# A change to a kernel

A Trainium2 kernel in raw Bass. Each change is traced through the code before it is run; then its result is given, and at the end why.

## The inputs

From the reference program:

~~~python
D_MODEL = 1024
BATCH = 1
SEQ = 256
DEPTH = 2
DEC_BATCH = 8
DEC_SEQ = 1
PAST_LEN = 2048
PAGE_SIZE = 128
F32 = jnp.float32
EPS = 1e-6
CHUNK = 128
N_EVEN = (DEPTH + 1) // 2
N_ODD = DEPTH // 2
D_FF = 2816
SSD_D_INNER = 2 * D_MODEL
SSD_HEAD_DIM = 64
SSD_HEADS = SSD_D_INNER // SSD_HEAD_DIM
SSD_GROUPS = 4
SSD_D_STATE = 128
SSD_CONV = 4
SSD_CONV_CH = SSD_D_INNER + 2 * SSD_GROUPS * SSD_D_STATE
RET_HEADS = 4
RET_QK = D_MODEL
RET_V = 2 * D_MODEL
RET_DK = RET_QK // RET_HEADS
RET_DV = RET_V // RET_HEADS
ROPE_BASE = 10000.0
AB_SIZES = (SSD_D_INNER, SSD_CONV_CH, SSD_HEADS, RET_QK, RET_QK, RET_V, RET_V)
IN_AB = sum(AB_SIZES)
M_HEADS = 4
M_QK = D_MODEL // 2
M_V = D_MODEL
M_DK = M_QK // M_HEADS
M_DV = M_V // M_HEADS
C_SIZES = (M_QK, M_QK, M_V, M_HEADS, M_HEADS, M_V)
IN_C = sum(C_SIZES)
MEM_LEN = 256
X_HEADS = 4
X_HEAD_DIM = D_MODEL // X_HEADS
kernel_name = 'hybrid_ssd_retention_mlstm_macaron_step'
~~~

The reference program's inputs, by name, type and shape:

~~~text
x_prompt: float32 [1, 256, 1024]
x_sample: float32 [8, 1, 1024]
cache_mem_k: float32 [2, 8, 256, 4, 256]
cache_mem_v: float32 [2, 8, 256, 4, 256]
state_conv: float32 [1, 8, 3, 3072]
state_ssm: float32 [1, 8, 32, 64, 128]
state_ret: float32 [1, 8, 4, 256, 512]
state_mlstm_c: float32 [1, 8, 4, 128, 256]
state_mlstm_n: float32 [1, 8, 4, 128]
state_mlstm_m: float32 [1, 8, 4]
mem_prompt: float32 [1, 256, 1024]
norm_ffn1: float32 [2, 1024]
w_ffn1_in: float32 [2, 1024, 5632]
w_ffn1_out: float32 [2, 2816, 1024]
norm_mix: float32 [2, 1024]
w_in_ab: float32 [1, 1024, 11296]
ssd_conv_w: float32 [1, 4, 3072]
ssd_conv_b: float32 [1, 3072]
ssd_dt_bias: float32 [1, 32]
ssd_a_log: float32 [1, 32]
ssd_d: float32 [1, 32]
ssd_norm: float32 [1, 2048]
w_out_ab: float32 [1, 4096, 1024]
w_in_c: float32 [1, 1024, 3080]
mlstm_i_bias: float32 [1, 4]
mlstm_f_bias: float32 [1, 4]
mlstm_norm: float32 [1, 1024]
w_out_c: float32 [1, 1024, 1024]
norm_xattn: float32 [2, 1024]
norm_mem: float32 [2, 1024]
w_xq: float32 [2, 1024, 1024]
w_xkv: float32 [2, 1024, 2048]
w_xo: float32 [2, 1024, 1024]
norm_ffn2: float32 [2, 1024]
w_ffn2_in: float32 [2, 1024, 5632]
w_ffn2_out: float32 [2, 2816, 1024]
norm_final: float32 [1024]
~~~

## The kernel

This version passes the check below. Parts that the changes do not touch are left out, as marked.

~~~python
from contextlib import ExitStack
import numpy as np
import concourse.bass as bass
from concourse import mybir
F32 = mybir.dt.float32
F32R = mybir.dt.float32r
ALU = mybir.AluOpType
ACT = mybir.ActivationFunctionType
AX = mybir.AxisListType.X
P = 128
D = 1024
KD = D // P
NP = 256
NS = 8
T = NP + NS
# ... lines 16 to 21 left out
CT = CONV_CH // P
RH, RDK, RDV = 4, 256, 512
# ... lines 24 to 28 left out
def build(nc, A, O):
    with ExitStack() as ctx:
# ... lines 31 to 33 left out
        def place(name, shape, dt=F32, at=None):
            n = int(np.prod(shape[1:])) * 4
            if at is None:
                at = top[0]
                top[0] += (n + 31) // 32 * 32
            return nc.alloc_sbuf_tensor_at(name, shape, dt, offset=at)
# ... lines 40 to 46 left out
        ident = place("ident", [P, P])
# ... lines 48 to 52 left out
        rstd4 = place("rstd4", [P, 4, T], at=tab_at)
        dtab_at = top[0]
        dtab = place("dtab", [P, RH, NP])
        tail = place("tail", [P, 2 * RH])
        cols = place("cols", [P, 64])
# ... lines 58 to 63 stand in the diff
        ms = place("ms", [P, T])
        rstdm_at = top[0]
        rstdm = place("rstdm", [P, 1, T])
        xt = place("xt", [P, 3, T])
        gate_at = top[0]
# ... lines 69 to 72 left out
        REG = top[0]
        psum = ctx.enter_context(nc.psum_tensor("psum", [P, 8, 512], F32))
# ... lines 75 to 108 left out
        def link(eng, which, ins):
            count[which] += 1
            ins.then_inc(order[which], 1)
            eng.wait_ge(order[which], count[which])
# ... lines 113 to 142 left out
        class Linear(Stage):
            def __init__(S, W, n, kt, tiles, parts, rhs, ready=None, act=None, dve=None, cpu=1, cols=T, turned=False, per=0, kwise=None, pool=None, hooks=None, early=False, ahead=None, straight=False, mid=None, kready=None, late=False):
                S.W, S.n, S.kt, S.tiles, S.parts, S.rhs = W, n, kt, tiles, parts, rhs
                S.ready, S.eact, S.edve, S.cpu, S.cols, S.turned, S.per = ready, act, dve, cpu, cols, turned, per
# ... lines 147 to 181 left out
            def pe(S, e):
                if S.ready:
                    S.ready(e)
                def mul(i, r):
                    c, half, par = S.c0 + r, r % S.cpu, (S.use0 + r // S.cpu) % 2
# ... lines 187 to 307 left out
        def residual(W, n, kt, tiles, parts, rhs, scale, gcol, ready=None, cpu=1, hooks=None, by_token=False, kwise=None, final=None, kready=None):
# ... lines 309 to 330 left out
            def dve(e, l, par, use):
                ps = psum[:, 2 * par:2 * par + tiles, 0:T]
                xs = x[:, l * tiles:(l + 1) * tiles, :]
                if by_token:
                    part = ht[:, par:par + 1, :]
                    link(e, "dve", e.scalar_tensor_tensor(out=part, in0=ps, scalar=scale, in1=rstd1[:, :, :], op0=ALU.mult, op1=ALU.mult))
                    e.tensor_tensor(xs, xs, part, ALU.add).then_inc(bank_free, 1)
                else:
                    e.scalar_tensor_tensor(out=xs, in0=ps, scalar=scale, in1=xs, op0=ALU.mult, op1=ALU.add).then_inc(bank_free, 1)
# ... lines 340 to 344 left out
            def pool(S, e):
                e.wait_ge(bank_free, u0 + 2)
                e.memset(acc[:, :, :], 0.0).then_inc(acc_done, 1)
                def add(i, r):
# ... lines 349 to 359 left out
                    e.tensor_tensor(acc[:, at, :], acc[:, at, :], sq[:, at, :], ALU.add).then_inc(acc_done, 1)
# ... lines 361 to 524 left out
        class Head(Stage):
            n0, a0 = tot["tp"], tot["app"]
            def sp(S, e):
                src = A["x_prompt"].rearrange("o (b p) d -> p (o b) d", p=P)
                for half in range(2):
                    c = slice(half * 512, (half + 1) * 512)
                    e.dma_start(xtok[:, :, c], src[:, :, c]).then_inc(x_in[half], 16)
            def pool(S, e):
                e.memset(cols[:, 62:63], 1.0).then_inc(chunk_done, SLOTS)
                e.memset(cols[:, 63:64], 1.0).then_inc(bank_free, 2)
                e.memset(cols[:, 60:61], 1.0).then_inc(h_ready, 2)
# ... lines 536 to 545 left out
                e.dma_start(tail[:, :], A["c_tail"]).then_inc(consts, 16)
            def pe(S, e):
                e.wait_ge(ident_in, 16)
                e.wait_ge(xs_in, 32)
                e.transpose(psum[:, 6, 0:16], p1[0:16, :], ident[0:16, 0:16]).then_inc(tp_done, 1)
# ... lines 551 to 570 left out
            def act(S, e):
                e.dma_start(ident[:, :], A["c_ident"]).then_inc(ident_in, 16)
# ... lines 573 to 576 left out
                half = KD * P
# ... lines 578 to 589 left out
                nc.scalar.activation(whi[:, 0, 0:half], raw[:, 0, 0:half], ACT.Copy).then_inc(first_half, 1)
                e.wait_ge(tpa, 3)
                S.high(e, 4)
                nc.scalar.activation(whi[:, 0, half:2 * half], raw[:, 0, half:2 * half], ACT.Copy).then_inc(hi_done, 1)
# ... lines 594 to 603 left out
                nc.scalar.activation(rtok[0:NS, 2:3], rtok[0:NS, 2:3], ACT.Sqrt, scale=1.0 / D, bias=cols[0:NS, 61:62]).then_inc(tok, 1)
            def dve(S, e):
                half = KD * P
# ... lines 607 to 616 left out
                e.tensor_tensor(wlo[:, 0, 0:half], raw[:, 0, 0:half], whi[:, 0, 0:half].bitcast(F32), ALU.subtract).then_inc(first_half, 1)
# ... lines 618 to 630 left out
        class HeadSpread(Stage):
            def pe(S, e):
# ... lines 633 to 635 left out
                e.matmul(psum[:, SSB, NP:T], rtok[0:NS, 2:3].to_broadcast([NS, P]), ident[0:NS, 0:NS], start=True, stop=True).then_inc(tok, 1)
# ... lines 637 to 741 left out
        SB = 5
# ... lines 743 to 748 left out
        def mixer_ab():
            W = A["w_in_ab"][0]
            R0, R1 = REG, REG + CT * T * 4
# ... lines 752 to 803 left out
            def conv_taps(e, l, par):
                e.wait_ge(conv_own, l + 1)
                n = 0
                for j in (2, 1, 0):
                    for q in range(2):
# ... lines 809 to 813 left out
                        e.scalar_tensor_tensor(out=a, in0=(sg, ht)[par][:, q, 0:NP - d], scalar=w_conv(j, l, q),
                                               in1=a, op0=ALU.mult, op1=ALU.add).then_inc(conv_seq, 1)
            def conv_dve(e, l, par, use):
# ... lines 817 to 820 left out
                nc.vector.memset(cols[:, 59:60], 0.0).then_inc(bank_free, 1)
# ... lines 822 to 835 left out
            class TurnX(Stage):
                def __init__(S, l):
                    S.l = l
                def pe(S, e):
# ... lines 840 to 842 left out
                    for q in range(4):
                        c = (q % 2) * 256 + (q // 2) * P
                        m = e.transpose(psum[:, 4, c:c + P], xbc[:, 2 * S.l + q // 2, (q % 2) * P:(q % 2 + 1) * P], ident[:, :])
# ... lines 846 to 857 left out
            class SmallNumbers(Stage):
# ... lines 859 to 865 left out
                def dve(S, e):
                    e.wait_ge(d_in, 1)
                    e.tensor_copy(cols[0:32, 40:44:2], psum[0:32, 5, 0:2])
                    e.tensor_copy(cols[:, 0:16], psum[:, 5, 2:18]).then_inc(d_in, 1)
                    e.wait_ge(d_in, 2)
            class Select(Stage):
# ... lines 872 to 877 stand in the diff
                def dve(S, e):
                    e.wait_ge(consts, CONSTS)
                    link(e, "dve", e.tensor_tensor(rot[:, :, :], rot[:, :, :], rstd1[:, :, :].to_broadcast([P, 4, T]), ALU.mult))
            L_xbc = after_norm(W, 12, by_cols(W, 2048), straight=True, act=conv_act, dve=conv_dve,
# ... lines 882 to 884 left out
            def dt_dve(e, l, par, use):
                link(e, "dve", e.tensor_tensor(rw[:, 1, :], psum[0:32, 2 * par, 0:T], rstd1[0:32, 0, :], ALU.mult))
                e.tensor_scalar(rw[:, 0, :], rw[:, 1, :], cols[0:32, 40:41], None, ALU.add).then_inc(bank_free, 1)
# ... lines 888 to 895 left out
            class ConvEnd(Stage):
                def dve(S, e):
# ... lines 898 to 900 left out
                    for j in range(3):
                        w = g2[:, j * CT:(j + 1) * CT].unsqueeze(2).to_broadcast([P, CT, NS])
                        link(e, "dve", e.tensor_tensor(jh[:, :, :], hist[:, :, j:24:3], w, ALU.mult))
                        e.tensor_tensor(v, v, jh[:, :, :], ALU.add).then_inc(conv_seq, 1)
# ... lines 905 to 917 left out
            class Rows(Stage):
# ... lines 919 to 922 left out
                def dve(S, e):
# ... lines 924 to 927 left out
                    link(e, "dve", e.scalar_tensor_tensor(out=rw[:, 2, :], in0=rw[:, 0, :], scalar=0.0, in1=rw[:, 1, :],
                                                          op0=ALU.max, op1=ALU.add))
                    e.wait_ge(exp_a, 1)
                    link(e, "dve", e.tensor_scalar(rw[:, 3, :], rw[:, 2, :], cols[0:32, 41:42], None, ALU.mult))
                    e.wait_ge(ones_set, 1)
                    for b in range(2):
                        s = slice(b * P, (b + 1) * P)
                        link(e, "dve", e.tensor_tensor_scan(rw[:, 4, s], ones[0:32, :], rw[:, 3, s], 0.0, ALU.mult, ALU.add))
                    c = lambda j: cols[0:32, j:j + 1]
                    link(e, "dve", e.tensor_scalar(rw[:, 5, 0:P], rw[:, 4, 0:P], rw[:, 4, P - 1:P], None, ALU.subtract))
                    link(e, "dve", e.tensor_tensor(c(43), rw[:, 4, P - 1:P], rw[:, 4, NP - 1:NP], ALU.add))
                    link(e, "dve", e.tensor_scalar(rw[:, 6, 0:P], rw[:, 4, 0:P], c(43), None, ALU.subtract))
                    e.tensor_scalar(rw[:, 6, P:NP], rw[:, 4, P:NP], rw[:, 4, NP - 1:NP], None, ALU.subtract).then_inc(ncs_done, 1)
                    e.wait_ge(w_done, 2)
                    link(e, "dve", e.tensor_tensor(rw[:, 6, 0:NP], rw[:, 6, 0:NP], rw[:, 2, 0:NP], ALU.mult))
                    e.tensor_copy(rw[:, 5, P:P + NS], rw[:, 2, NP:T]).then_inc(rows_done, 1)
                def act(S, e):
                    e.wait_ge(d_in, 2)
                    nc.scalar.activation(cols[0:32, 41:42], cols[0:32, 42:43], ACT.Exp).then_inc(exp_a, 1)
                    e.wait_ge(abs_done, 1)
                    link(e, "act", nc.scalar.activation(rw[:, 1, :], rw[:, 1, :], ACT.Exp, scale=-1.0))
# ... lines 949 to 952 left out
            def rotary(dst, c, get):
                def dve(e, l, par, use):
# ... lines 955 to 960 left out
                    go(e.tensor_tensor(dst[:, bass.ds(l * 2 + 1, 1), :], ht[:, 0:1, :], sg[:, 1:2, :], ALU.add))
# ... lines 962 to 1147 left out
            def ssd_out_pair(e, j):
# ... lines 1149 to 1152 left out
                e.scalar_tensor_tensor(out=v, in0=v, scalar=dcol[:, j:j + 1], in1=psum[:, 6 + j % 2, 0:NP], op0=ALU.mult,
                                       op1=ALU.add).then_inc(y_out_, 1)
# ... lines 1155 to 1175 left out
            qkb = place("qkb", [P, RH, NS], at=R2 + 39296)
# ... lines 1177 to 1205 left out
            qk_made = sem_of("ret_qk_made")
            st_view = lambda t, u: t[0, u // 2].rearrange("(j two) d n -> (two d) j n", two=2)[:, 8 * (u % 2):8 * (u % 2) + 8, :]
            class SampleStart(Stage):
                def dve(S, e):
# ... lines 1210 to 1214 left out
                    e.tensor_tensor(qks[:, :, :], qf[:, :, NP:T], kf[:, :, NP:T], ALU.mult).then_inc(qk_made, 1)
            class SSDSample(Stage):
# ... lines 1217 to 1256 left out
                def update(S, e, u):
# ... lines 1258 to 1260 left out
                    for j in range(8):
                        v, n = hb[:, u % 4, j, :], (j // 4) * P
                        ins = e.scalar_tensor_tensor(out=v, in0=psum[:, 5 - u % 2, n:n + P], scalar=xdt[:, 8 * (u % 2) + j, b:b + 1],
                                                     in1=v, op0=ALU.mult, op1=ALU.add)
                    ins.then_inc(h_new, 1)
                    e.wait_ge(h_new, u + 1)
                    for j in range(8):
# ... lines 1268 to 1270 left out
                        e.tensor_tensor_reduce(jk[:, j % 4, :], hb[:, u % 4, j, :], psum[:, 5 - u % 2, c:c + P],
                                               1.0, 0.0, ALU.mult, ALU.add, ysm[:, 8 * (u % 2) + j, b:b + 1]).then_inc(hy_done, 1)
# ... lines 1273 to 1341 left out
            vsx = place("vsx", [40, 2048], F32R, at=R0 + 16 * T * 4)
            sb = place("sb", [P, SB, 2, 512], at=R2 + 16896)
            buf = s_buf
            sdec = sem_of("ret_decayed")
            vb_done = sem_of("ret_vb")
            s_new = sem_of("ret_s_new")
            s_used = sem_of("ret_s_used")
            qk_sum = sem_of("ret_qk_sum")
# ... lines 1350 to 1362 stand in the diff
                      Rows40(vf[:, 8:16, :], vsx[:, 1024:2048], 8, 6, at_least(rows_lo, tot["rows"]))]
            v_rows_ready = tot["rows"]
            def v_row(e, i):
                if i >= 2:
                    e.wait_ge(s_new, i - 1)
                b, h = item(i)
                spread40(e, psum[:, 6 + i % 2, :], b, vsx[:, h * 512:(h + 1) * 512]).then_inc(vb_done, 1)
            class RetLoad(Stage):
                def pool(S, e):
                    e.wait_ge(ro_done, 2 * RH)
                    e.wait_ge(rS_done, 2 * RH)
# ... lines 1374 to 1377 left out
            class RetStart(Stage):
                def pe(S, e):
                    e.wait_ge(qk_made, 1)
                    e.wait_ge(hy_done, 8 * (2 * NS - 1))
                    for d in range(2):
                        m = e.matmul(psum[:, 5, QC:QC + 32], ones[:, :], qks[:, d:8:2, :], start=d == 0, stop=d == 1)
                    m.then_inc(qk_sum, 1)
                    e.wait_ge(rows_lo, v_rows_ready)
                def dve(S, e):
                    link(e, "dve", e.memset(qm[:, :, :, :], 0.0))
# ... lines 1388 to 1394 stand in the diff
            def set_q(e, h):
                e.tensor_copy(qm[:, h % 2, :, 0:64:9], qs[:, 2 * h:2 * h + 2, :]).then_inc(q_set, 1)
            class RetItem(Stage):
                def __init__(S, i):
                    S.i = i
                def pool(S, e):
                    j = S.i + SB
                    if j < N_RET:
                        e.wait_ge(s_out[buf(j)], 16 * (j // SB))
                        load_s(e, j)
                def pe(S, e):
                    i = S.i
                    b, h = item(i)
                    v_row(e, i)
                    if i == 0:
# ... lines 1410 to 1421 stand in the diff
                    e.dma_start(sv(O[9], i), sb[:, buf(i), :, :]).then_inc(s_out[buf(i)], 16)
                def act(S, e):
                    i = S.i
                    if i >= 2:
                        S.keep(e, i - 2)
                    e.wait_ge(s_used, i + 1)
                    v = sb[:, buf(i), :, :]
                    nc.scalar.activation(v, v, ACT.Copy, scale=gam[item(i)[1]]).then_inc(sdec, 1)
                def update(S, e, i):
# ... lines 1431 to 1433 left out
                    for d in range(2):
                        v = sb[:, buf(i), d, :]
                        ins = e.scalar_tensor_tensor(out=v, in0=psum[:, 6 + i % 2, :], scalar=ks[:, 2 * h + d, b:b + 1], in1=v,
                                                     op0=ALU.mult, op1=ALU.add)
# ... lines 1438 to 1445 left out
            yl = place("yl", [P, 16, T], F32R, at=R0)
            y = xbc[:, 0:16, :]
            def gated_late(dst, stash, q0, final, ready=None):
# ... lines 1449 to 1453 left out
                def mul(e, l, par):
                    e.wait_ge(gate_ready, l + (q0 + 1))
                    d = dst[:, 2 * l:2 * l + 2, 0:NP]
                    ins = e.tensor_tensor(d, d, (sg, ht)[par][:, :, 0:NP], ALU.mult)
                    if l == final - 1:
                        ins.then_inc(y_gated, 1)
                    else:
                        link(e, "dve", ins)
# ... lines 1462 to 1476 left out
            class SSDOut(Stage):
                def dve(S, e):
# ... lines 1479 to 1481 left out
                    link(e, "dve", e.tensor_tensor(v, v, dcol[:, :].unsqueeze(2).to_broadcast([P, 16, NS]), ALU.mult))
                    link(e, "dve", e.tensor_tensor(v, v, ysm[:, :, :], ALU.add))
# ... lines 1484 to 1507 left out
            ag, dg, g_last = gated_late(vf, gs, qg, 8, ready=at_least(ro_out, 2 * RH))
            rss = place("rss", [P, RH, NS], at=R2 + 38272)
            rstd_r = place("rstd_r", [P, RH, NP], at=dtab_at)
            class RetCopy(Stage):
                def __init__(S, h):
                    S.h = h
# ... lines 1514 to 1520 stand in the diff
            heads = lambda a: a.rearrange("p (h t) b -> p h t b", h=RH)
            sqs = sq[:, 0, 0:P].rearrange("p (t b) -> p t b", b=NS)
            class RetOut(Stage):
                def __init__(S):
                    S.grp = tot["grp"]
                def pe(S, e):
                    e.wait_ge(rr_copied, RH)
# ... lines 1528 to 1535 stand in the diff
                def dve(S, e):
                    e.wait_ge(rr_turned, 1)
                    e.wait_ge(ret_tail, 1)
                    for q in range(2):
                        v = heads(r8)[:, q:RH:2, :, :]
                        ins = e.tensor_tensor(v, v, psum[:, 4 + 2 * q, 0:P].rearrange("p (h t b) -> p h t b", h=RH, b=NS)[:, q:RH:2, :, :], ALU.add)
# ... lines 1542 to 1547 left out
            class RetSplit(Stage):
                def pe(S, e):
                    e.wait_ge(ret_tail, 3)
                    for t in range(4):
                        m = e.matmul(psum[:, 4, 0:RH * NS], ones[:, :], heads(sqs)[:, :, t, :], start=t == 0, stop=t == 3)
                    m.then_inc(ret_tail, 1)
                def dve(S, e):
                    e.wait_ge(ret_tail, 4)
                    e.tensor_scalar(rss[:, :, :], psum[:, 4, 0:RH * NS].rearrange("p (h b) -> p h b", h=RH), 1.0 / RDV, EPS, ALU.mult, ALU.add).then_inc(ret_tail, 1)
                    e.wait_ge(gate_ready, qg + 8)
                    link(e, "dve", e.tensor_tensor(r8, r8, gs[:, :, :], ALU.mult))
                    e.wait_ge(ret_tail, 6)
                    link(e, "dve", e.reciprocal(rss[:, :, :], rss[:, :, :]))
                    e.tensor_tensor(heads(r8), heads(r8), rss[:, :, :].unsqueeze(2).to_broadcast([P, RH, 4, NS]), ALU.mult).then_inc(ret_tail, 1)
# ... lines 1562 to 1568 left out
            t4 = lambda G: slice(4 * G, 4 * G + 4)
# ... lines 1570 to 1587 left out
            for h in range(RH - 1):
                ret_at[slot(NS * h + NS - 1) + 1].insert(0, RetCopy(h))
            ret_at[slot(N_RET - 1)].extend([RetCopy(RH - 1), RetLast()])
# ... lines 1591 to 1611 left out
            steps_over.extend([(cb_done, 4), (cb_ready, 4), (bc_done, 32), (bc_free, 32), (e_diag, 16), (e_done, 32), (att_ready, 32),
                               (y_done, 32), (y_out_, 16), (dte_done, 1), (dte_ready, 1), (xw_ready, 16), (st_done, 16), (st_out, 4),
                               (dec_done, 2 * NS), (bcb_done, 2 * NS), (h_new, 2 * NS), (hy_done, 16 * NS), (ssd_out, 1), (rs_done, RH),
                               (ra_ready, RH), (ro_done, 2 * RH), (ro_out, 2 * RH), (rS_done, 2 * RH), (rS_out, 2 * RH),
                               (sdec, NS * RH), (vb_done, NS * RH), (s_new, NS * RH), (s_used, NS * RH), (rr_copied, RH), (q_set, RH),
                               (qk_made, 2), (qk_sum, 1), (y_gated, 2)])
            Wo = A["w_out_ab"][0]
            def one_half(half):
# ... lines 1620 to 1625 left out
            def add_y(e, l, par, use):
                xs = x[:, l:l + 1, :]
                e.tensor_tensor(xs, xs, psum[:, 2 * par:2 * par + 1, 0:T], ALU.add).then_inc(bank_free, 1)
# ... lines 1629 to 1673 left out
        def cross(layer):
# ... lines 1675 to 1839 left out
            class Scores(Stage):
# ... lines 1841 to 1854 left out
                def dve(S, e):
                    for u in (2 * S.h, 2 * S.h + 1):
                        e.wait_ge(X["score"], 8 * lc + u + 1)
                        link(e, "dve", e.tensor_reduce(B.st[:, 0, u:u + 1], psum[:, 4 + u % 2, 0:MEM], AX, ALU.max))
# ... lines 1859 to 1864 left out
            class Divide(Stage):
                def __init__(S, h0):
                    S.h0 = h0
                def dve(S, e):
                    u0 = 2 * S.h0
                    e.wait_ge(X["exp"], 8 * lc + u0 + 4)
                    link(e, "dve", e.reciprocal(B.st[:, 3, u0:u0 + 4], B.st[:, 2, u0:u0 + 4]))
# ... lines 1872 to 1903 left out
            LV = Linear(W, 4, KD, 2, by_cols(W, D), (B.mh, B.ml), dve=v_out, cols=256, turned=True, early=True, late=True,
# ... lines 1905 to 1922 left out
        def mixer_c():
            W = A["w_in_c"][0]
            R = REG
            NB = 9
# ... lines 1927 to 1935 left out
            ee = place("cee", [P, 4, 384], at=R + 54560)
            qk = place("cqk", [P, 2, 384], at=R + 60704)
            den = place("cden", [P, 4, NP], at=R + 63776)
            vsr = place("cvs", [40, 1024], F32R, at=R + 67872)
# ... lines 1940 to 1945 stand in the diff
            fib = place("cfib", [P, 4, 24], at=small + 64)
            ki = place("cki", [P, 4, NS], at=small + 448)
            nT = place("cnT", [P, NS, 4], at=small + 576)
            qn = place("cqn", [P, 2, NS, 4], at=small + 704)
            dn = place("cdn", [P, NS, 4], at=small + 960)
            qkb = place("cqkb", [P, NS, 4], at=small + 1088)
# ... lines 1952 to 1954 left out
            cb = place("ccb", [P, NB, 2, 256], at=small + 2080)
# ... lines 1956 to 1958 left out
            names = ("abs", "ln", "rows", "wl", "srow", "sexp", "fi", "bgd", "qk", "qkm", "bc", "ebc", "gap", "exp", "att", "den",
                     "rden", "num", "hh", "st", "stc", "n_new", "qn", "dns", "vb", "dec", "cnew", "cused", "kt", "vt", "qm", "tail", "nt")
# ... lines 1961 to 1971 left out
            moved = [16 * len([p for p in range(PAIRS) if p % NB == j]) for j in range(NB)]
            cview = lambda t, p: t[0, 2 * (p % 4):2 * (p % 4) + 2, p // 4].rearrange("b d e -> d b e")
            def load_c(e, p):
                e.dma_start(cb[:, p % NB, :, :], cview(A["state_mlstm_c"], p)).then_inc(cin[p % NB], 16)
            class Load(Stage):
                def pool(S, e):
                    region_free(e)
                    with nc.allow_non_contiguous_dma(reason="a few numbers, one on each partition"):
                        e.dma_start(cols[0:4, 44:45], A["mlstm_i_bias"].rearrange("l h -> h l")).then_inc(mtok2, 16)
                        e.dma_start(cols[0:4, 45:46], A["mlstm_f_bias"].rearrange("l h -> h l")).then_inc(mtok2, 16)
# ... lines 1982 to 1984 left out
                    for p in range(NB):
                        load_c(e, p)
                    e.memset(vtm[:, :, :, 256:257], 1.0)
                    on(e.memset(qm[:, :, :], 0.0), "qm")
# ... lines 1989 to 1994 left out
            def gates(e, l, par, use):
                e.wait_ge(mtok2, 48)
                e.tensor_tensor(gr[0:4, 2, :], psum[0:4, 2 * par, 0:T], rstd1[0:4, 0, :], ALU.mult)
                link(e, "dve", e.tensor_tensor(gr[0:4, 3, :], psum[64:68, 2 * par, 0:T], rstd1[64:68, 0, :], ALU.mult))
                e.tensor_scalar(gr[:, 0, :], gr[:, 2, :], cols[0:4, 44:45], None, ALU.add)
                e.tensor_scalar(gr[:, 1, :], gr[:, 3, :], cols[0:4, 45:46], None, ALU.add).then_inc(bank_free, 1)
            class PromptGates(Stage):
                def dve(S, e):
                    go = lambda ins: link(e, "dve", ins)
# ... lines 2004 to 2007 left out
                    c = slice(0, NP)
                    go(e.tensor_tensor_scan(gr[:, 4, 0:P], ones[0:4, :], gr[:, 3, 0:P], 0.0, ALU.mult, ALU.add))
                    go(e.tensor_tensor_scan(gr[:, 4, P:NP], ones[0:4, :], gr[:, 3, P:NP], gr[:, 4, P - 1:P], ALU.mult, ALU.add))
# ... lines 2011 to 2014 left out
                    on(e.tensor_scalar(cols[0:4, 46:47], gr[:, 7, NP - 1:NP], -1.0, None, ALU.mult), "rows")
                def act(S, e):
                    need(e, "abs", 1)
                    link(e, "act", nc.scalar.activation(gr[:, 2, :], gr[:, 2, :], ACT.Exp, scale=-1.0))
# ... lines 2019 to 2021 left out
            class SampleGates(Stage):
                def dve(S, e):
                    go = lambda ins: link(e, "dve", ins)
                    go(e.tensor_tensor(sm[:, 1, :], gr[:, 3, NP:T], sm[:, 0, :], ALU.add))
# ... lines 2026 to 2032 left out
                def pool(S, e):
                    need(e, "srow", 1)
                    with nc.allow_non_contiguous_dma(reason="the stabilisers: 36 numbers"):
                        store(e, "pool", O[14].rearrange("l o h -> (l h) o"), cols[0:4, 46:47])
                        store(e, "pool", O[15][0].rearrange("b h -> h b"), sm[:, 2, :])
            class SampleFactors(Stage):
                def pe(S, e):
                    need(e, "sexp", 1)
                    for h in range(MH):
                        m = e.matmul(psum[:, 4, h * 24:(h + 1) * 24], ident[0:4, h:h + 1].to_broadcast([4, P]), sm[:, 3:6, :].rearrange("h q b -> h (q b)"), start=True, stop=True)
                    on(m, "fi")
                def act(S, e):
                    need(e, "fi", 1)
                    on(nc.scalar.activation(fib[:, :, :], psum[:, 4, 0:96].rearrange("p (h q) -> p h q", h=4), ACT.Copy), "bgd")
            class MaskQ(Stage):
# ... lines 2048 to 2053 stand in the diff
                    S.h = h
                def pe(S, e):
                    h = S.h
                    if h == 0:
                        need(e, "bgd", 1)
# ... lines 2059 to 2066 left out
                    for j in range(2):
                        m = e.matmul(psum[:, 7, j * NP:(j + 1) * NP], ident[0:4, h:h + 1].to_broadcast([4, P]), gr[:, 6 + j, 0:NP], start=True, stop=True)
                    on(m, "bc")
                def dve(S, e):
# ... lines 2071 to 2075 left out
                    e.tensor_scalar(ee[:, h, 0:NP], psum[:, 7, 0:NP], gcs[:, 0, h:h + 1], 0.0, ALU.add, ALU.min)
                    on(e.tensor_scalar(ee[:, h, NP:384], psum[:, 7, P:NP], gcs[:, 1, h:h + 1], 0.0, ALU.add, ALU.min), "gap")
# ... lines 2078 to 2091 left out
            class TurnK(Stage):
                def __init__(S, j):
                    S.j = j
                def pe(S, e):
                    if S.j:
                        need(e, "kt", S.j)
                    for i in range(4):
                        m = e.transpose(psum[:, 6, (i % 2) * 256 + (i // 2) * P:(i % 2) * 256 + (i // 2 + 1) * P],
                                        k[:, 2 * S.j + i // 2, (i % 2) * P:(i % 2 + 1) * P], ident[:, :])
# ... lines 2101 to 2109 left out
            class SampleN(Stage):
                def dve(S, e):
                    go = lambda ins: link(e, "dve", ins)
# ... lines 2113 to 2118 left out
                    on(e.tensor_tensor(nT[:, :, :], nT[:, :, :], by_b(ki[:, :, :]), ALU.add), "n_new")
                    need(e, "n_new", 1)
                    on(e.tensor_tensor(qn[:, 0, :, :], nT[:, :, :], by_b(q[:, :, NP:T]), ALU.mult), "qn")
            class SampleSums(Stage):
# ... lines 2123 to 2126 left out
                def dve(S, e):
                    go = lambda ins: link(e, "dve", ins)
                    need(e, "dns", 1)
                    d = psum[:, 4, 0:32].rearrange("p (b h) -> p b h", b=NS)
                    e.tensor_copy(qkb[:, :, :], psum[:, 4, 32:64].rearrange("p (b h) -> p b h", b=NS))
# ... lines 2132 to 2145 left out
            class TurnV(Stage):
                def __init__(S, h):
                    S.h = h
                def pe(S, e):
# ... lines 2150 to 2156 left out
                    for i in range(4):
                        m = e.transpose(psum[:, 7, (i % 2) * 256 + (i // 2) * P:(i % 2) * 256 + (i // 2 + 1) * P],
                                        v[:, 2 * h + i // 2, (i % 2) * P:(i % 2 + 1) * P], ident[:, :])
                    on(m, "num")
                def act(S, e):
                    h = S.h
                    need(e, "num", 2 * h + 1)
                    if h == 0:
                        need(e, "qm", 1)
                    on(nc.scalar.activation(vtm[:, :, h, 0:256], psum[:, 7, :].rearrange("p (b n) -> p b n", b=2), ACT.Copy), "vt")
            class RowsV(Stage):
# ... lines 2168 to 2171 left out
                def pe(S, e):
# ... lines 2173 to 2175 left out
                    for i in range(2):
                        e.transpose(psum[0:40, 6, i * P:(i + 1) * P], v[:, 2 * h + i, T - 40:T], ident[:, :])
                        m = e.transpose(psum[0:NS, 6, i * P:(i + 1) * P], v[:, 2 * h + i, NP:T], ident[:, :])
# ... lines 2179 to 2186 left out
            class Values(Stage):
                def __init__(S, h, before):
                    S.h, S.before = h, before
                def pe(S, e):
# ... lines 2191 to 2196 left out
                    for i in range(2):
                        c = slice(i * P, (i + 1) * P)
# ... lines 2199 to 2202 left out
                def dve(S, e):
                    h = S.h
                    go = lambda ins: link(e, "dve", ins)
# ... lines 2206 to 2215 left out
            class State(Stage):
# ... lines 2217 to 2230 left out
                def pool(S, e):
                    if S.h < MH - 1:
                        return
                    need(e, "stc", MH)
# ... lines 2235 to 2241 stand in the diff
                    S.p = p
                def pe(S, e):
                    p, h = S.p, S.p // 4
                    if p == 0:
                        need(e, "qm", 2)
# ... lines 2247 to 2253 stand in the diff
                    need(e, "cused", p + 1)
                    for i in range(2):
                        b = 2 * (p % 4) + i
                        c = cb[:, p % NB, i, :]
                        ins = nc.scalar.activation(c, c, ACT.Copy, scale=fib[:, h, b:b + 1])
                    on(ins, "dec")
            class Update(Stage):
# ... lines 2261 to 2273 left out
                def dve(S, e):
# ... lines 2275 to 2277 left out
                    for i in range(2):
                        b = 2 * (p % 4) + i
                        c = cb[:, p % NB, i, :]
                        ins = e.scalar_tensor_tensor(out=c, in0=psum[:, 6, i * 256:(i + 1) * 256], scalar=ki[:, h, b:b + 1], in1=c, op0=ALU.mult, op1=ALU.add)
                    on(ins, "cnew")
                def keep(S, e, p):
                    need(e, "cnew", p + 1)
                    e.dma_start(cview(O[11], p), cb[:, p % NB, :, :]).then_inc(cout[p % NB], 16)
# ... lines 2286 to 2290 left out
                def pool(S, e):
                    if 1 <= S.p <= PAIRS - NB:
                        S.refill(e, S.p - 1)
                def refill(S, e, p):
                    e.wait_ge(cout[p % NB], base[p % NB] + 16)
                    load_c(e, p + NB)
            tot["stores"] += 80
            pending.extend([(stored["pool"], tot["stores"])] + [(c, n + m) for c, n, m in zip(cout, base, moved)])
            vs = v[:, :, NP:T]
            vs4 = vs.rearrange("p (h i) b -> p h i b", h=MH)
            by_hi = lambda a: a.rearrange("p b h -> p h b").unsqueeze(2).to_broadcast([P, MH, 2, NS])
            sqs = sq[:, 0, 0:64].rearrange("p (t b) -> p t b", b=NS)
# ... lines 2303 to 2311 stand in the diff
                    stats_out(e)
# ... lines 2313 to 2320 stand in the diff
                def dve(S, e):
                    go = lambda ins: link(e, "dve", ins)
                    go(e.tensor_tensor(vs4, vs4, by_hi(qkb[:, :, :]), ALU.mult))
                    need(e, "tail", 3)
                    for j in range(2):
                        o = vs4[:, j:MH:2, :, :]
                        ins = e.tensor_tensor(o, o, psum[:, 4 + 3 * j, 0:64].rearrange("p (h i b) -> p h i b", h=MH, i=2)[:, j:MH:2, :, :], ALU.add)
                    go(ins)
                    on(e.tensor_tensor(vs4, vs4, by_hi(dn[:, :, :]), ALU.mult), "tail")
                def act(S, e):
                    need(e, "tail", 4)
                    on(nc.scalar.activation(sqs, vs, ACT.Square), "tail")
            class ColsNorm(Stage):
                def pe(S, e):
                    need(e, "tail", 5)
                    for i in range(2):
                        m = e.matmul(psum[:, 4, 0:32], ones[:, :], sqs[:, i:8:2, :], start=i == 0, stop=i == 1)
                    on(m, "tail")
                def dve(S, e):
                    go = lambda ins: link(e, "dve", ins)
                    go(e.tensor_tensor(vs, vs, g1[:, G_M:G_M + 8].unsqueeze(2).to_broadcast([P, 8, NS]), ALU.mult))
                    need(e, "tail", 6)
                    on(e.tensor_scalar(rss[:, :, :], psum[:, 4, 0:32].rearrange("p (h b) -> p h b", h=MH), 1.0 / MDV, EPS, ALU.mult, ALU.add), "tail")
                    need(e, "tail", 8)
                    go(e.reciprocal(rss[:, :, :], rss[:, :, :]))
                    go(e.tensor_tensor(vs4, vs4, rss[:, :, :].unsqueeze(2).to_broadcast([P, MH, 2, NS]), ALU.mult))
                def act(S, e):
                    need(e, "tail", 7)
                    on(nc.scalar.activation(rss[:, :, :], rss[:, :, :], ACT.Sqrt), "tail")
                    nc.scalar.activation(cols[:, 58:59], ones[:, 0:1], ACT.Sigmoid)
            class ColsSplit(Stage):
                def __init__(S, last):
                    S.t, S.n, S.gates = (slice(6, 8), 11, 4) if last else (slice(0, 6), 8, 3)
                def dve(S, e):
                    c = S.t
                    e.wait_ge(gate_ready, q_gate + S.gates)
                    on(e.tensor_tensor(vs[:, c, :], vs[:, c, :], so[:, c, NP:T], ALU.mult), "tail")
                    need(e, "tail", S.n + 2)
                    on(e.tensor_tensor(ol[:, c, NP:T], vs[:, c, :], oh[:, c, NP:T].bitcast(F32), ALU.subtract), "tail")
                def act(S, e):
                    need(e, "tail", S.n + 1)
                    on(nc.scalar.activation(oh[:, S.t, NP:T], vs[:, S.t, :], ACT.Copy), "tail")
# ... lines 2363 to 2371 left out
            def scale_gate(e, l, par, use):
                e.tensor_tensor(so[:, 2 * l:2 * l + 2, :], psum[:, 2 * par:2 * par + 2, 0:T], rstd_two, ALU.mult).then_inc(gate_scaled, 1)
                e.wait_ge(gate_scaled, l + (q_gate + 1))
                nc.vector.memset(cols[:, 59:60], 0.0).then_inc(bank_free, 1)
# ... lines 2376 to 2392 left out
            for h in range(MH):
                t2 = slice(2 * h, 2 * h + 2)
                stats.append(behind(lambda: Stat(v[:, t2, :], 1, 2, rstd4[:, h:h + 1, :], lambda e, t, h=h: need(e, "hh", h + 1) if t == 0 else None, n=NP)))
            stats_out = at_least(sd_done, g0 + 4)
            for h in range(MH):
                t2 = slice(2 * h, 2 * h + 2)
                norms.append(behind(lambda: Apply(v[:, t2, :], 1, 2, rstd4[:, h:h + 1, :], G_M + 2 * h, None, None, n=NP, out=v[:, t2, :], groups_done=g0 + h + 1)))
            v_split = tot["app"]
            for h in range(MH):
                t2 = slice(2 * h, 2 * h + 2)
# ... lines 2403 to 2442 left out
        class TurnY(Stage):
            def __init__(S, t):
                S.t = t
            def pe(S, e):
# ... lines 2447 to 2450 left out
                e.transpose(psum[0:NS, y_bank(2, t // 4), c], yT[:, t, NP:T], ident[:, :]).then_inc(tp_done, 1)
# ... lines 2452 to 2454 left out
        class LastNorm(Stage):
# ... lines 2456 to 2465 left out
            def dve(S, e):
                e.wait_ge(xss_done, S.n)
                e.tensor_scalar(rstdc[:, 0:2], psum[:, S.bank, 0:2], 1.0 / D, EPS, ALU.mult, ALU.add)
                e.tensor_scalar(rstdc[0:NS, 2:3], psum[0:NS, S.bank, 2:3], 1.0 / D, EPS, ALU.mult, ALU.add).then_inc(y_scaled, 1)
# ... lines 2470 to 2477 left out
        class Final(Stage):
# ... lines 2479 to 2481 left out
            def act(S, e):
                e.wait_ge(tp_done, S.t0 + KD)
                e.wait_ge(xrs_done, S.n)
                for half in range(2):
                    nc.scalar.activation(ytok[:, 0, half * 512:(half + 1) * 512], psum[:, y_bank(0, half), :], ACT.Copy, scale=rstdc[:, 0:1]).then_inc(tpa, 1)
                nc.scalar.activation(ystok[:, 0:512], psum[0:NS, y_bank(2, 0), :], ACT.Copy, scale=rstdc[0:NS, 2:3]).then_inc(tpa, 1)
            def dve(S, e):
                e.wait_ge(tp_done, S.t0 + KD)
                for half in range(2):
                    e.tensor_scalar(ytok[:, 1, half * 512:(half + 1) * 512], psum[:, y_bank(1, half), :], rstdc[:, 1:2], None, ALU.mult).then_inc(tpd, 1)
                e.tensor_scalar(ystok[:, 512:1024], psum[0:NS, y_bank(2, 1), :], rstdc[0:NS, 2:3], None, ALU.mult).then_inc(tpd, 1)
            def sp(S, e):
                a, d = (S.t0 + 1) // 2, S.t0 // 2
                for half in range(2):
                    c = slice(half * 512, (half + 1) * 512)
                    e.wait_ge(tpa, a + half + 1)
                    store(e, "sp", O[0][0, 0:P, c], ytok[:, 0, c])
                    e.wait_ge(tpd, d + half + 1)
# ... lines 2500 to 2542 left out
def constants():
# ... lines 2544 to 2546 left out
    half = RDK // 2
# ... lines 2548 to 2570 left out
~~~

## The check

Each version is built for the chip and then run in the instruction-level simulator with its race detector on. The run must end, and the outputs must be finite and agree with the reference within bounds. A version can fail by a data race, a semaphore race, a deadlock, NaN or inf, wrong values, a read of memory that it has not written, or a refusal by the build. The simulator fills memory that was never written with NaN and refuses most reads of bytes that still belong to an earlier tile.

## Change 1, to the kernel above

~~~diff
--- before.py
+++ after.py
@@ -58,6 +58,7 @@
         dcol = cols[:, 0:16]
         eps = cols[:, 61:62]
         sum2 = cols[0:16, 48:56]
+        group_sum = cols[0:104, 16:32].rearrange("p (q b) -> p q b", q=2)
         sel = place("sel", [40, NS], F32R)
         norm_at = top[0]
         sq = place("sq", [P, 2, T])
@@ -872,6 +873,8 @@
                 def dve(S, e):
                     e.tensor_tensor(sel[:, :], ident[0:40, 0:NS], ident[0:40, 32:40], ALU.add).then_inc(sel_done, 1)
                     e.tensor_tensor(sum2, ident[0:16, 0:8], ident[0:16, 8:16], ALU.add)
+                    for q in range(2):
+                        e.tensor_tensor(group_sum[:, q, :], ident[0:104, 32 * q:32 * q + NS], ident[0:104, 64 + 32 * q:64 + 32 * q + NS], ALU.add)
                     link(e, "dve", e.tensor_tensor(ones3[:, :], ident[0:96, 0:32], ident[0:96, 32:64], ALU.add))
                     e.tensor_tensor(pick[:, :], ones3[:, :], ident[0:96, 64:96], ALU.add).then_inc(sel_done, 1)
             class RotScale(Stage):
@@ -1350,13 +1353,14 @@
             rr_turned = sem_of("ret_rows_turned")
             q_set, rr_copied, ret_tail = sem_of("ret_q_set"), sem_of("ret_rows_copied"), sem_of("ret_tail")
             qm = place("qm", [P, 2, 2, 64], at=rstdm_at)
-            rrow = place("rrow", [P, 2, 512], at=R0 + 16 * T * 4)
+            rrow = place("rrow", [P, RH, 512], at=R0 + 16 * T * 4)
             gam = [1.0 - 2.0 ** (-5 - h) for h in range(RH)]
             item = lambda i: (i % NS, i // NS)
             sv = lambda t, i: t[0, i % NS, i // NS].rearrange("(two p) n -> p two n", two=2)
             N_RET = NS * RH
             QC = 0
-            row_of = lambda h: slice(64 + 32 * (h % 2), 64 + 32 * (h % 2) + NS)
+            lane = lambda d, half: slice(32 * (2 * d + half), 32 * (2 * d + half) + NS)
+            part_of = lambda h: slice((h % 2) * 256, (h % 2) * 256 + 256)
             def load_s(e, i):
                 e.dma_start(sb[:, buf(i), :, :], sv(A["state_ret"], i)).then_inc(s_in[buf(i)], 16)
             v_rows = [Rows40(vf[:, 0:8, :], vsx[:, 0:1024], 8, 6, all_of(at_least(ro_out, 2 * RH), at_least(rS_out, 2 * RH))),
@@ -1388,7 +1392,8 @@
                     for h in range(2):
                         set_q(e, h)
                     e.wait_ge(qk_sum, 1)
-                    e.tensor_copy(qkb[:, :, :], psum[:, 5, QC:QC + 32].rearrange("p (h b) -> p h b", h=RH)).then_inc(qk_made, 1)
+                    link(e, "dve", e.tensor_copy(qkb[:, :, :], psum[:, 5, QC:QC + 32].rearrange("p (h b) -> p h b", h=RH)))
+                    e.memset(psum[:, 5, :], 0.0).then_inc(qk_made, 1)
                     e.wait_ge(qk_made, 2)
                     v = vf[:, :, NP:T].rearrange("p (h t) b -> p h t b", h=RH)
                     e.tensor_tensor(v, v, qkb[:, :, :].unsqueeze(2).to_broadcast([P, RH, 4, NS]), ALU.mult)
@@ -1410,12 +1415,13 @@
                         e.wait_ge(qk_made, 2)
                     if b == 0:
                         e.wait_ge(q_set, h + 1)
-                        if h >= 2:
-                            e.wait_ge(rr_copied, h - 1)
+                        if h >= 1:
+                            e.wait_ge(rr_copied, h)
                     e.wait_ge(s_in[buf(i)], 16 * (i // SB + 1))
                     for d in range(2):
-                        m = e.matmul(psum[row_of(h), 5, :], qm[:, h % 2, d, b * NS:(b + 1) * NS], sb[:, buf(i), d, :],
-                                     start=b == 0 and d == 0, stop=b == NS - 1 and d == 1)
+                        for half in range(2):
+                            m = e.matmul(psum[lane(d, half), 5, part_of(h)], qm[:, h % 2, d, b * NS:(b + 1) * NS], sb[:, buf(i), d, half * 256:half * 256 + 256],
+                                         start=b == 0, stop=b == NS - 1)
                     m.then_inc(s_used, 1)
                 def keep(S, e, i):
                     e.wait_ge(s_new, i + 1)
@@ -1514,7 +1520,7 @@
                 def dve(S, e):
                     h = S.h
                     e.wait_ge(s_used, NS * (h + 1))
-                    e.tensor_scalar(rrow[row_of(h), h // 2, :], psum[row_of(h), 5, :], gam[h], None, ALU.mult).then_inc(rr_copied, 1)
+                    e.tensor_scalar(rrow[0:104, h, 0:256], psum[0:104, 5, part_of(h)], gam[h], None, ALU.mult).then_inc(rr_copied, 1)
                     if h + 2 < RH:
                         set_q(e, h + 2)
             r8 = vf[:, :, NP:T]
@@ -1528,8 +1534,8 @@
                     e.wait_ge(sd_done, S.grp)
                     e.wait_ge(s_new, N_RET - 1)
                     for t in range(16):
-                        r = row_of(t // 4)
-                        m = e.transpose(psum[:, 4 + 2 * (t // 4 % 2), t * NS:(t + 1) * NS], rrow[r, t // 8, (t % 4) * P:(t % 4 + 1) * P], ident[r, r])
+                        m = e.matmul(psum[:, 4 + 2 * (t // 4 % 2), t * NS:(t + 1) * NS], rrow[0:104, t // 4, (t % 2) * P:(t % 2 + 1) * P], group_sum[:, t // 2 % 2, :],
+                                     start=True, stop=True)
                         if t == 11:
                             m.then_inc(rr_turned, 1)
                     m.then_inc(ret_tail, 1)
@@ -1940,6 +1946,7 @@
             cmask = place("cmask", [P, 3 * P], at=R + 71968)
             qm = place("cqm", [P, 4, 64], at=R + 73504)
             rrow = place("crr", [P, 512], at=R + 74528)
+            pair_sum = group_sum
             dtmp = place("cdt", [P, NP], at=R + 76576)
             small = R + 77600
             gcs = place("cgcs", [P, 4, 4], at=small)
@@ -2048,6 +2055,9 @@
                 def dve(S, e):
                     need(e, "bgd", 1)
                     need(e, "qm", 1)
+                    for j in range(2):
+                        e.tensor_tensor(pair_sum[:, j, :], ident[0:104, 64 * j:64 * j + NS], ident[0:104, 64 * j + 32:64 * j + 32 + NS], ALU.add)
+                    link(e, "dve", e.memset(psum[:, 5, :], 0.0))
                     on(e.tensor_tensor(qm[:, :, 0:64:9], q[:, :, NP:T], fib[:, :, 0:NS], ALU.mult), "qm")
             class Scores(Stage):
                 def __init__(S, h):
@@ -2235,7 +2245,7 @@
                     store(e, "pool", O[10][0, 0].rearrange("h d e -> d h e"), cst[:, :, 0:256])
                     with nc.allow_non_contiguous_dma(reason="the prompt's n: 512 numbers"):
                         store(e, "pool", O[12][0, 0].rearrange("h d -> d h"), cst[:, :, 256])
-            row_of = lambda h: slice(64 + 32 * (h % 2), 64 + 32 * (h % 2) + NS)
+            lane = lambda h, i: slice(64 * (h % 2) + 32 * i, 64 * (h % 2) + 32 * i + NS)
             col_of = lambda h: slice((h // 2) * 256, (h // 2 + 1) * 256)
             class Read(Stage):
                 def __init__(S, p):
@@ -2247,7 +2257,7 @@
                     e.wait_ge(cin[p % NB], base[p % NB] + 16 * (p // NB + 1))
                     for i in range(2):
                         b = 2 * (p % 4) + i
-                        m = e.matmul(psum[row_of(h), 5, col_of(h)], qm[:, h, b * NS:(b + 1) * NS], cb[:, p % NB, i, :], start=b == 0, stop=b == NS - 1)
+                        m = e.matmul(psum[lane(h, i), 5, col_of(h)], qm[:, h, b * NS:(b + 1) * NS], cb[:, p % NB, i, :], start=p % 4 == 0, stop=p % 4 == 3)
                     on(m, "cused")
                 def act(S, e):
                     p, h = S.p, S.p // 4
@@ -2303,9 +2313,7 @@
             class RowsOut(Stage):
                 def dve(S, e):
                     need(e, "cused", PAIRS)
-                    for r in (slice(64, 72), slice(96, 104)):
-                        ins = e.tensor_copy(rrow[r, :], psum[r, 5, :])
-                    on(ins, "tail")
+                    on(e.tensor_copy(rrow[0:104, :], psum[0:104, 5, :]), "tail")
             class ColsOut(Stage):
                 def pe(S, e):
                     need(e, "tail", 1)
@@ -2313,8 +2321,8 @@
                     need(e, "hh", 4)
                     for t in range(8):
                         h, i = t // 2, t % 2
-                        r = row_of(h)
-                        m = e.transpose(psum[:, 4 + 3 * (h % 2), t * NS:(t + 1) * NS], rrow[r, (h // 2) * 256 + i * P:(h // 2) * 256 + (i + 1) * P], ident[r, r])
+                        m = e.matmul(psum[:, 4 + 3 * (h % 2), t * NS:(t + 1) * NS], rrow[0:104, (h // 2) * 256 + i * P:(h // 2) * 256 + (i + 1) * P], pair_sum[:, h % 2, :],
+                                     start=True, stop=True)
                         if t == 5:
                             on(m, "tail")
                     on(m, "tail")
~~~

### Trace

1. The hunks in order.
- `group_sum`: a new view of `cols[0:104, 16:32]`, shape [104, 2, 8].
- `Select.dve`: two VectorE adds fill `group_sum` from `ident`.
- `rrow` grows to [P, 4, 512] at `R0 + 16*T*4`. `row_of` becomes `lane(d, half)` and `part_of(h)`.
- `RetStart.dve`: the `qkb` copy is linked, a memset of PSUM bank 5 is added, and `qk_made` moves onto the memset.
- `RetItem.pe`: the `rr_copied` wait becomes `h`; four matmuls per item go into bank 5.
- `RetCopy.dve`: reads `psum[0:104, 5, part_of(h)]` into `rrow[0:104, h, 0:256]`.
- `RetOut.pe`: transposes become matmuls with `group_sum`, banks 4 and 6.
- `mixer_c`: `pair_sum = group_sum`; `MaskQ.dve` rewrites it and clears bank 5.
- `Read.pe`: `lane(h, i)` with flags on `p % 4`. `RowsOut`: one copy of 104 partitions. `ColsOut`: matmuls with `pair_sum`, banks 4 and 7.

2. `group_sum` contents and place. For q=0 it is `ident[:, 0:8] + ident[:, 64:72]`, selecting rows 0-7 and 64-71. For q=1 it is `ident[:, 32:40] + ident[:, 96:104]`, selecting rows 32-39 and 96-103. The printed users of `cols` are 0:16, 40:47, 48:56 and 58:64, so 16:32 meets none of them. The writes precede the `link` on `ones3`, where VectorE waits for completion, and `sel_done` follows on `pick`. Both inputs start at partition 0.

3. Retention accumulation. The lanes are (0,0) 0-7, (0,1) 32-39, (1,0) 64-71 and (1,1) 96-103, one quadrant each. By the Trainium skill, "PSUM — Partial Sum Buffer", a first matmul clears the written-bits of the whole bank on the quadrants it writes, and leaves the data. At h=0, b=0 each matmul starts its own quadrant in columns 0:256, and b=1..7 add. At h=1, b=0 (i=8) the start clears the bits over head 0's finished columns; the data stays and nothing adds onto head 0's data again. At h=2 columns 0:256 are overwritten by a start. At i=31 all four stop. One group is open per quadrant at a time. Each output is 256 fp32 columns, and the output partitions start at 0, 32, 64 and 96, all legal.

4. Bank 5 ordering in retention. The memset follows `link` on the `qkb` copy, so it cannot overtake that read. The copy follows `e.wait_ge(qk_sum, 1)`, which in `RetStart.pe` lies behind `hy_done`. `qk_made` is 1 from `SampleStart` and 2 from the memset, matching `(qk_made, 2)`. PE waits `qk_made >= 2` at i=0. `RetCopy(h)` reads all four quadrants after `s_used >= 8(h+1)`, the last matmul of head h. Could head h+1 write during that read? At i=8 PE waits `rr_copied >= 1`, at i=16 `>= 2`, at i=24 `>= 3`, so it cannot.

5. Can the tighter wait deadlock? PE at i=8 needs `RetCopy(0)`, placed by `ret_at[slot(NS*h + NS-1) + 1].insert(0, RetCopy(h))` at the head of the slot after item 7. It needs only `s_used >= 8`, given by item 7. VectorE work ahead of it belongs to earlier slots, whose updates need `v_row` and `sdec` of items up to about 7, and `v_row(e, i)` comes before the `rr_copied` wait. `q_set >= 2` at h=1 comes from `RetStart`; `q_set >= 3` comes from `RetCopy(0)`. `slot` is left out; the printed lines form no cycle.

6. `rrow` space. `R0 + 16*T*4` is offset 16896. Four heads of 512 fp32 take 8192 bytes, ending at 25088. `vsx` at the same address is 2048×4 = 8192 bytes, and `R1 - R0` is 24×264×4 = 25344. The footprint stays inside.

7. `rrow` against `vsx` in partitions. `vsx = place("vsx", [40, 2048], F32R, at=R0 + 16 * T * 4)` holds partitions 0-39. The old `rrow` writes went to `row_of(h)`, partitions 64-71 or 96-103, disjoint from `vsx`. The new write is `rrow[0:104, h, 0:256]`, which includes partitions 0-39. In bytes from the common base it covers h×2048 to h×2048+1024. `vsx[:, h*512:(h+1)*512]` covers h×2048 to h×2048+2048. So `RetCopy(h)` overwrites half of head h's slice of `vsx` and no other head's slice.

8. Is that slice dead by then? It is read by `spread40(e, ..., b, vsx[:, h*512:(h+1)*512])` in `v_row(e, i)` for i = 8h..8h+7, on PE. In `RetItem.pe` the line `v_row(e, i)` comes first and the four state matmuls follow, with `m.then_inc(s_used, 1)` on the last. The Trainium skill, "TensorE: Matmul & The Clock Gate", states that matmuls start and end in program order, so an increment on the last covers the earlier ones. `s_used >= 8(h+1)` therefore comes after `v_row` of i = 8h+7: i=7 for h=0, i=15 for h=1, i=31 for h=3. In addition, `update` of item i on VectorE reads `psum[:, 6 + i % 2]`, though its waits are left out. No later `v_row` reads head h's slice. The writers `Rows40` finish before `rows_lo >= v_rows_ready`, which PE waits on in `RetStart`. The overlap is ordered by the `s_used` wait.

9. `RetOut` indices. Tile t belongs to head t//4; its quarter t%4 splits into half `t // 2 % 2` and column block `t % 2`. For t=0: `rrow[:, 0, 0:128]` with q=0 sums lanes (0,0) and (1,0), value columns 0-127. For t=6: head 1, half 1, block 0, columns 256-383 from lanes 32 and 96. For t=15: head 3, half 1, block 1. The other rows of 0:104 hold zeros from the memset, so no NaN multiplies a zero selector. The contraction over 104 partitions starts at partition 0 on both operands. Each matmul has its own start and nothing accumulates. `rr_copied >= RH` precedes the reads.

10. `mixer_c`. `pair_sum` j=0 selects rows 0-7 and 32-39, j=1 rows 64-71 and 96-103, matching `lane(h, 0)` and `lane(h, 1)` for h%2=j. For h=0, p=0..3, lane i gathers b = i, 2+i, 4+i, 6+i, with start at p=0 and stop at p=3. For h=2, p=8 starts the same quadrants in columns 256:512 after head 0 has stopped. The masked `qm` leaves other rows zero, so the two lanes add correctly. The rewrite and the memset sit before the `link`; "qm" reaches 2 after it, and `Read` waits `need(e, "qm", 2)` at p=0. `ColsOut` follows through "cused" and "tail". The last reader of `group_sum`, `RetOut.pe`, ends before `ret_tail`, which VectorE waits on a layer earlier. Any other use of bank 5 around `MaskQ` lies in lines left out; the printed stages use banks 4, 6 and 7. `RowsOut` reads memset or matmul data after "cused" reaches `PAIRS`, and "tail" still rises once.

11. No printed line leads to a failure. The riskiest new access is `RetCopy`'s write over `vsx` partitions 0-39, closed by `e.wait_ge(s_used, NS * (h + 1))`. Next comes the bank 5 memset in `MaskQ`, closed forward by `need(e, "qm", 2)`, with its earlier neighbours unprinted. The version is expected to pass.

Verdict before the run: it passes the check (chance of passing: 66 in 100).

### Result

The version passed the check. It also gave the right result on a Trainium2 chip.

## Why change 1 passed

A near version failed with a data race:

~~~text
PsumBankConflict: PSUM bank conflict (core 0): DVE READ(psum) and the earlier PE WRITE(psum) both use PSUM bank 5, partitions 0-31, and nothing orders them: the earlier instruction is PE instruction #4171 and engine DVE is only synchronized with PE instructions through #4169.
Prior Instruction I-3958 :  PE Matmult wait:S[s_in3]>=32 out=[dt.float32@psum_set+2816:[[4096, 8], [1, 256]]] in=[dt.float32@sb_126_set+3072:[[5120, 128], [1, 256]], dt.float32@qm_127_set+128:[[256, 128], [1, 8]]] start_tensor_calc=True stop_tensor_calc=False tile_size=(128, 32) tile_position=(0, 0) 
[cut]
~~~

From that version to this one:

~~~diff
--- before.py
+++ after.py
@@ -1416,6 +1416,6 @@
                     if b == 0:
                         e.wait_ge(q_set, h + 1)
-                        if h >= 2:
-                            e.wait_ge(rr_copied, h - 1)
+                        if h >= 1:
+                            e.wait_ge(rr_copied, h)
                     e.wait_ge(s_in[buf(i)], 16 * (i // SB + 1))
                     for d in range(2):
~~~

The fragile place is PSUM bank 5. Before the change, `row_of(h)` gave even heads partitions 64-71 and odd heads 96-103, so `RetCopy(h)` and head h+1's matmuls used different quadrants, and waiting for `rr_copied >= h - 1` was enough. Now every head writes all four quadrants through `lane(d, half)`, and `RetCopy` reads `psum[0:104, 5, part_of(h)]`. Consecutive heads differ only in columns. The Trainium skill, "PSUM — Partial Sum Buffer", states that two engines in one bank and quadrant collide even on disjoint columns.

`e.wait_ge(rr_copied, h)` under `if h >= 1` closes this: items 8, 16 and 24 wait for 1, 2 and 3 copies.

The near version kept the old wait, so item 8 waited for no copy. In the message, I-3958 starts a group at tile position (0, 0). Its output offset 2816 = 5×512 + 256 is bank 5, columns 256:512, an odd head. A start means b = 0, so the item is 8 or 24. The wait `s_in3 >= 32` picks item 8: 16×(8//5+1) = 32, while item 24 would wait for 80. The line of the DVE read is cut from the message. The only printed DVE read of bank 5 at that point is `RetCopy(0)`, whose one printed wait is `s_used >= 8`. By that skill page such a collision raises an error on a chip; no chip run of the near version is shown.

The trace in hindsight. Step 4 decided it: it asked whether head h+1 could write bank 5 during `RetCopy(h)`'s read and closed this with the waits 1, 2, 3 at i = 8, 16, 24, the line the near version lacks. Step 11 ranked the `rrow` write over `vsx` as riskiest and did not list this wait.

Step 5 rested on the left-out `slot`, step 6 on CT = 24 (3072/128, `CONV_CH` left out), step 8 on the left-out `spread40`, and step 10 on unprinted uses of bank 5 near `MaskQ`. The pass settles these doubts for the check: no deadlock and no race reported.

To carry over. When a change spreads matmul outputs over more quadrants of a PSUM bank, recheck every wait between those matmuls and the bank's readers per bank and quadrant. A wait that lagged one group because neighbouring groups used different quadrants is not enough by itself once they share a bank and quadrant; disjoint columns do not protect.
